# A change to a kernel

A Trainium2 kernel in raw Bass. Each change is traced through the code before it is run; then its result is given, and at the end why.

## The inputs

From the reference program:

~~~python
D_MODEL = 1024
BATCH = 1
SEQ = 256
DEPTH = 2
CHUNK = 64
Q_BLOCK = 128
EPS = 1e-6
N_A_LAYERS = DEPTH // 2
N_B_LAYERS = DEPTH - N_A_LAYERS
A_HEADS = 6
A_HEAD_DIM = 128
A_WIDTH = A_HEADS * A_HEAD_DIM
CONV_K = 4
B_HEADS = 6
QK_NOPE = 128
QK_ROPE = 64
V_HEAD = 128
Q_LORA = 256
KV_LORA = 256
B_WIDTH = B_HEADS * V_HEAD
ROPE_THETA = 10000.0
N_MEM = 256
MEM_HEADS = 4
MEM_HEAD_DIM = 64
MEM_WIDTH = MEM_HEADS * MEM_HEAD_DIM
D_FF = 2816
MIX_WIDTH = A_WIDTH + MEM_WIDTH
A_IN = 4 * A_WIDTH + 2 * A_HEADS + MEM_WIDTH
B_IN = Q_LORA + MEM_WIDTH
DEPTH_2 = 1
D_MIX = D_MODEL
W_POOL = D_MIX // 4
W_SCONV = D_MIX // 4
W_CONF = D_MIX // 4
W_ATTN = D_MIX // 4
POOL_WINDOWS = (2, 4, 8, 16)
N_POOL_GROUPS = len(POOL_WINDOWS)
POOL_GROUP = W_POOL // N_POOL_GROUPS
SCONV_K = 3
CONF_K = 31
N_HEADS = 4
HEAD_V = W_ATTN // N_HEADS
HEAD_QK = HEAD_V // 2
SPLIT_SIZES = (W_POOL, W_SCONV, W_SCONV, W_SCONV, W_CONF, W_CONF, W_ATTN, W_ATTN, W_ATTN)
D_IN = sum(SPLIT_SIZES)
def setup_inputs(seed=0):
    out = dict(first_inputs(seed))
    for name, value in second_inputs(seed + 1).items():
        if name != "x":
            out[name + "_2"] = value
    return out
def setup_inputs(seed=0):
    import zlib
    import numpy as np
    out = dict(_drawn_inputs(seed))
    spreads = {}
    factors = {'ffn1_norm': 3.597,
     'ffn2_norm': 4.316,
     'mem_norm': 8.0,
     'a_out_norm': 4.748,
     'b_q_norm': 8.0,
     'kv_in_norm': 8.0,
     'kv_lat_norm': 8.0,
     'conf_dw_b_2': 5.305,
     'conf_ln_g_2': 3.932,
     'conf_ln_b_2': 8.0,
     'q_norm_g_2': 4.413,
     'k_norm_g_2': 4.621,
     'lam_q2_2': 2.791,
     'lam_k2_2': 8.0,
     'subln_g_2': 3.512,
     'pool_scale_2': 2.743,
     'norm2_g_2': 3.075}
    for name, (base, spread) in spreads.items():
        noise = np.random.default_rng([zlib.crc32(name.encode()), seed]).standard_normal(out[name].shape)
        drawn = base * np.exp(spread * noise) if base else spread * noise
        out[name] = __import__('jax').numpy.asarray(drawn.astype(out[name].dtype))
    for name, factor in factors.items():
        out[name] = (out[name] * factor).astype(out[name].dtype)
    return out
~~~

## The kernel

This version passes the check below. Parts that the changes do not touch are left out, as marked.

~~~python
import concourse.bass as bass
from concourse import mybir
from contextlib import ExitStack
P = 128
SEQ = 256
TB = SEQ // P
D = 1024
KB = D // P
FF = 2816
CW = 256
STEPS = FF // CW
TILE = KB * CW
# ... lines 13 to 16 left out
HALF = 64
AH = 6
BH = 6
MH = 4
LEVELS = 6
# ... lines 22 to 48 left out
    at, where = 0, {}
# ... lines 50 to 54 left out
VERSIONS = ["ffn0", "ain", "mem", "out0", "ffn1", "ffn2", "bin", "out1", "ffn3", "in2", "out2", "ffn4"]
# ... lines 56 to 117 left out
    for part in IN2_ORDER:
# ... lines 119 to 124 left out
def program(nc, d, out):
# ... lines 126 to 133 left out
    version = {name: v for v, name in enumerate(VERSIONS)}
# ... lines 135 to 139 left out
    before = dict(zip(VERSIONS[1:], VERSIONS))
# ... lines 141 to 149 left out
    with ExitStack() as ctx:
        enter = ctx.enter_context
        def sb(name, shape, dt=f32):
            return enter(nc.sbuf_tensor(name, shape, dt))
        S = {n: enter(nc.semaphore(n)) for n in SEMS}
# ... lines 155 to 158 left out
        X = sb("x_res", [P, TB, D])
        T8 = sb("t8", [P, KB, SEQ])
# ... lines 161 to 174 left out
        SMALL = sb("small", [P, 256])
# ... lines 176 to 183 left out
        PS = enter(nc.psum_tensor("ps", [P, 8, 512], f32))
# ... lines 185 to 187 left out
        def con(name, a=0, n=None):
            lo, hi = CC[name]
            return CON[:, lo + a:(hi if n is None else lo + a + n)]
# ... lines 191 to 201 left out
        def bank(b, w=512):
            return PS[:, b, 0:w]
# ... lines 204 to 223 left out
        HW = TB * AH * HALF
        MT = G1[:, 0:HW].rearrange("p (a b) -> p a b", b=HALF)
        V0, ST = (area(Y0 + U + i * HW, AH, P) for i in range(2))
        AT = Y0 + 3 * U
# ... lines 228 to 231 left out
        LT = area(AT + 5 * HW, TB * AH, P)
        KSQ = area(AT + 5 * HW, AH, SEQ)
        XM, XT, P1 = (area(AT + (7 + i) * HW, TB * AH, HALF) for i in range(3))
# ... lines 235 to 334 left out
        def _(sp):
            for tb in range(TB):
                sp.dma_start(X[:, tb, 0:512], d["x"][tb * P:(tb + 1) * P, 0:512]).then_inc(S["x_loaded"], 16)
            sp.dma_start(RAW[:, 0, 0:TILE // 2], d["tiles"][0, :, 0:TILE // 2]).then_inc(S["w_first"], 16)
            sp.dma_start(RAW[:, 0, TILE // 2:], d["tiles"][0, :, TILE // 2:]).then_inc(w_loaded[0], 16)
            for tb in range(TB):
                sp.dma_start(X[:, tb, 512:], d["x"][tb * P:(tb + 1) * P, 512:]).then_inc(S["x_right"], 16)
# ... lines 342 to 345 left out
                sp.dma_start(RAW[:, n % RING, 0:w], d["tiles"][n, :, 0:w]).then_inc(w_loaded[n % RING], 16)
# ... lines 347 to 353 left out
        def _(act):
# ... lines 355 to 379 left out
            def norm(name):
                squares(X, MSV, x_ready(name))
                deviation(name)
            def operand_hi(name):
                act.wait_ge(S["tile_used"], last_use(name, 1))
                for p in range(4):
                    act.wait_ge(S["t8_ready"], 4 * t8_no[name] + p + 1)
                    nc.scalar.activation(XH[:, 2 * p:2 * p + 2, :], T8[:, 2 * p:2 * p + 2, :],
                                         ACT.Copy).then_inc(S["hi_ready"], 1)
            def turned_hi(name, u):
                half, tb = divmod(u, 2)
                if version[name]:
                    act.wait_ge(S["tile_used"], last_use(name, half))
                act.wait_ge(S["xt_ps"], 4 * turn_no[name] + u + 1)
                for k in range(4):
                    kb = 4 * half + k
# ... lines 396 to 402 stand in the diff
                        if tb == 0:
                            act.wait_ge(S["gu_ps"], STEPS * f + s + 1)
                        else:
                            act.wait_ge(S["tile_used"], n0 + 2 if s == 0 else n0 + 3 * s + 1)
                        if s == 0 and tb == 0 and name in SCALES:
                            act.wait_ge(S["norm_rs"], scale_no[name] + 1)
                        nc.scalar.activation(SG[:, tb, :], bank(gu_bank(s, tb), CW), ACT.Silu,
                                             scale=RSV[:, tb:tb + 1]).then_inc(S["sg_ready"], 1)
                def hidden_hi(s):
                    act.wait_ge(S["ht_ps"], STEPS * f + s + 1)
                    nc.scalar.activation(HH[:, 2 * (s % 2):2 * (s % 2) + 2, :], pairs(bank(6)), ACT.Copy).then_inc(S["h_hi"], 1)
                if name != "ffn0":
                    for u in range(4):
                        turned_hi(name, u)
                w_hi(n0 + 2)
                if first:
                    first()
# ... lines 420 to 426 stand in the diff
                    w_hi(n0 + 3 * s + 3)
                    if mid:
                        mid(s)
                    if s < STEPS - 1:
                        w_hi(n0 + 3 * s + 4)
                    hidden_hi(s)
                    if early:
                        early(s)
                w_hi(n0 + 3 * STEPS + 1)
# ... lines 436 to 438 left out
            nc.scalar.activation(TINY, con("ident", 0, 2), ACT.Copy)
# ... lines 440 to 451 left out
            def x_squares():
# ... lines 453 to 457 left out
                squares(X, MSV)
# ... lines 459 to 519 left out
            def values_out(r):
                act.wait_ge(S["vt_ps"], r + 1)
                for k in range(4):
                    tb, h = divmod(4 * r + k, AH)
# ... lines 524 to 526 left out
            def keys_out(r):
                act.wait_ge(S["vt_ps"], 5 - r)
                act.wait_ge(S["lvl_m"], 2 * LEVELS)
# ... lines 530 to 532 left out
                last.then_inc(S["vb_sb"], 1)
            def level_p1(s):
# ... lines 535 to 541 stand in the diff
            def mem_out(t):
                act.wait_ge(S["tile_used"], m0 + t + 1)
                dst = (MEM_K, MEM_V)[t % 2][t // 2]
                nc.scalar.activation(dst[:, :, :], pairs(bank(MEM_BANK[t])), ACT.Copy).then_inc(S["mem_evac"], 1)
            def m0_exp(u):
# ... lines 547 to 549 left out
                else:
                    act.wait_ge(S["act_ready"], 4 * version["mem"] + 4)
# ... lines 552 to 579 left out
            def heads_hi(k):
                tb, part = divmod(k, 2)
# ... lines 582 to 613 left out
            nc.scalar.activation(ED, PS[:, 7, 12:18], ACT.Exp).then_inc(S["gcol_sb"], 1)
# ... lines 615 to 633 left out
            nc.scalar.activation(SDK, PS[:, 7, 32:44], ACT.Sqrt, bias=EPS).then_inc(S["l2_sd"], 1)
# ... lines 635 to 641 left out
            nc.scalar.activation(LTS[0:HALF, :, :], LT[0:HALF, :, 0:HALF], ACT.Copy)
            nc.scalar.activation(LTS[HALF:P, :, :], LT[HALF:P, :, HALF:P], ACT.Copy).then_inc(S["lts_ready"], 1)
# ... lines 644 to 672 left out
            keys_out(1)
            act.wait_ge(S["ss_ps"], 2)
# ... lines 675 to 685 stand in the diff
                nc.scalar.activation(V0[:, 3 * hg:3 * hg + 3, :], heads(4 + hg), ACT.Copy).then_inc(S["vals_sb"], 1)
            m0_turned(1)
# ... lines 688 to 721 left out
                    nc.scalar.activation(SIN, ANG_S, ACT.Sin).then_inc(S["rope_tab"], 1)
                    nc.scalar.activation(COS, ANG_C, ACT.Sin).then_inc(S["rope_tab"], 1)
# ... lines 724 to 737 stand in the diff
                last = nc.scalar.activation(CK[:, tb, 2 * P + ROPE:], bank(7)[:, 2 * P:2 * P + ROPE], ACT.Copy, scale=r)
                link(last)
                nc.scalar.activation(CK[:, tb, 0:2 * P], bank(7, 2 * P), ACT.Copy, scale=r).then_inc(S["kv_sb"], 1)
            def kv_deviation():
# ... lines 742 to 768 stand in the diff
                elif s == 5:
# ... lines 770 to 788 stand in the diff
            n0 = tile0["bin"]
            norm("bin")
            act.wait_ge(S["tile_used"], n0 + 1)
            nc.scalar.activation(QM[:, :, :], PS[:, 5:7, 0:SEQ], ACT.Copy).then_inc(S["qm_ready"], 1)
# ... lines 793 to 946 left out
            def out2_hi(p):
                dst = HH[:, 2 * p:2 * p + 2, :] if p < 2 else XH[:, 4:6, :]
                j = 2 * OUT2_ORDER[p]
                nc.scalar.activation(dst, T8[:, j:j + 2, :], ACT.Copy).then_inc(S["hi_ready"], 1)
# ... lines 951 to 974 left out
            nc.scalar.activation(T8[:, 2:4, :], pairs(bank(3)), ACT.Copy).then_inc(S["mix_act"], 1)
# ... lines 976 to 1003 left out
        def _(dve):
# ... lines 1005 to 1009 left out
            def w_lo(n):
# ... lines 1011 to 1014 left out
                nc.vector.tensor_tensor(WL[:, n % RING, 0:w], RAW[:, n % RING, 0:w], WH[:, n % RING, 0:w],
                                        ALU.subtract).then_inc(S["w_split"], 1)
            def operand_lo_all(name):
                for p in range(4):
                    dve.wait_ge(S["hi_ready"], 4 * version[name] + p + 1)
                    nc.vector.tensor_tensor(XL[:, 2 * p:2 * p + 2, :], T8[:, 2 * p:2 * p + 2, :],
                                            XH[:, 2 * p:2 * p + 2, :], ALU.subtract).then_inc(S["act_ready"], 1)
            def turned_lo(name, u):
                half, tb = divmod(u, 2)
                dve.wait_ge(S["hi_ready"], 4 * version[name] + u + 1)
# ... lines 1025 to 1028 left out
                last.then_inc(S["act_ready"], 1)
# ... lines 1030 to 1042 left out
            def ffn(f, name, start, first=None, early=None):
                n0 = tile0[name]
                def hidden(s):
                    for tb in range(TB):
                        dve.wait_ge(S["sg_ready"], TB * (STEPS * f + s) + tb + 1)
                        nc.vector.scalar_tensor_tensor(out=HF[:, tb, :], in0=bank(gu_bank(s, tb))[:, CW:2 * CW],
                                                       scalar=RSV[:, tb:tb + 1], in1=SG[:, tb, :], op0=ALU.mult,
                                                       op1=ALU.mult).then_inc(S["h_raw"], 1)
                def hidden_lo(s):
                    dve.wait_ge(S["h_hi"], STEPS * f + s + 1)
                    half = slice(2 * (s % 2), 2 * (s % 2) + 2)
                    nc.vector.tensor_tensor(HL[:, half, :], pairs(bank(6)), HH[:, half, :], ALU.subtract).then_inc(S["h_ready"], 1)
                start()
                w_lo(n0 + 2)
                if first:
                    first()
                w_lo(n0 + 3)
                hidden(0)
                w_lo(n0 + 4)
                hidden_lo(0)
                for s in range(1, STEPS):
                    w_lo(n0 + 3 * s + 2)
                    hidden(s)
                    w_lo(n0 + 3 * s + 3)
                    if s < STEPS - 1:
                        w_lo(n0 + 3 * s + 4)
                    hidden_lo(s)
                    if early:
                        early(s)
# ... lines 1072 to 1123 left out
            ffn(0, "ffn0", ffn0_start, lambda: inverse("ffn0"), mem_normed)
# ... lines 1125 to 1135 left out
            def stacked(b, r=slice(0, P)):
                return PS[r, b, 0:AH * HALF].rearrange("p (a b) -> p a b", b=HALF)
# ... lines 1138 to 1149 left out
            def level_part(s, g):
                r = slice(AH * g, AH * g + AH)
                nc.vector.tensor_tensor(MT[:, r, :], LTS[:, r, :], over(con("level", s * HALF, HALF), AH), ALU.mult).then_inc(S["lvl_m"], 1)
            def next_part(s):
                for g in range(2):
                    dve.wait_ge(S["lvl_p1"], 2 * (s - 1) + g + 1)
                    if s == 1:
                        dve.wait_ge(S["lvl_xt"], g + 1)
                    level_part(s, g)
            def level_inverse(s):
                for g in range(2):
# ... lines 1161 to 1170 stand in the diff
                for k in range(4):
                    m = 4 * r + k
# ... lines 1173 to 1175 left out
            def m0_maxima(u):
                c = slice(2 * u, 2 * u + 2)
                dve.wait_ge(S["att_s"], u + 1)
                link(nc.vector.tensor_reduce(M0MX[:, c], pairs(bank(2 + u % 2)), axis=AX.X, op=ALU.max))
                nc.vector.tensor_scalar(M0NM[:, c], M0MX[:, c], -MEM_SCALE, None, ALU.mult).then_inc(S["att_nm"], 1)
            def out_sums(tb):
                for hg in range(2):
                    h = slice(6 * tb + 3 * hg, 6 * tb + 3 * hg + 3)
                    dve.wait_ge(S["o_sq"], 2 * tb + hg + 1)
                    last = nc.vector.tensor_reduce(OMS[:, h], OSQ[:, tb, 3 * hg * P:(3 * hg + 3) * P].rearrange("p (a b) -> p a b", b=P),
                                                   axis=AX.X, op=ALU.add)
# ... lines 1187 to 1202 left out
            def heads_lo(k):
                tb, part = divmod(k, 2)
# ... lines 1205 to 1241 left out
            for r in range(3):
                dve.wait_ge(S["rows_ps"], r + 4)
                dve.wait_ge(S["e_sb"], r + 1)
                for k in range(4):
                    m = 4 * r + k
                    last = nc.vector.scalar_tensor_tensor(out=LT[:, m, :], in0=bank(4 + r)[:, k * P:(k + 1) * P], scalar=RK[:, m:m + 1],
# ... lines 1248 to 1250 left out
            for r in range(3):
                dve.wait_ge(S["rows_ps"], r + 7)
                dve.wait_ge(S["mats_ready"], r + 4)
                v = LT[:, 4 * r:4 * r + 4, :]
# ... lines 1255 to 1259 left out
            for g in range(2):
                r = slice(AH * g, AH * g + AH)
                dve.wait_ge(S["lvl_m"], g + 1)
                nc.vector.tensor_tensor(XT[:, r, :], over(con("ident64"), AH), MT[:, r, :], ALU.subtract).then_inc(S["lvl_xt"], 1)
            for g in range(2):
                r = slice(AH * g, AH * g + AH)
                dve.wait_ge(S["lvl_p1"], g + 1)
                nc.vector.tensor_tensor(XM[:, r, :], over(con("ident64"), AH), stacked(4 + g), ALU.subtract).then_inc(S["lvl_x"], 1)
            next_part(1)
            w_lo(n0 + 14)
            conv(3)
# ... lines 1271 to 1289 stand in the diff
            level_inverse(5)
            m0_maxima(2)
            dve.wait_ge(S["lvl_p1"], 14)
            for g in range(2):
                dve.wait_ge(S["lvl_zt"], 2 * (LEVELS - 1) + g + 1)
                nc.vector.tensor_scalar(LT[0:HALF, AH * g:AH * g + AH, HALF:P], stacked(6 + g, slice(0, HALF)), -1.0, None,
# ... lines 1296 to 1328 left out
            dve.wait_ge(S["hi_ready"], 4 * version["out0"] + 1)
            nc.vector.tensor_tensor(HL[:, 0:2, :], pairs(bank(0)), HH[:, 0:2, :], ALU.subtract).then_inc(S["act_ready"], 1)
            w_lo(n0 + 19)
            dve.wait_ge(S["hi_ready"], 4 * version["out0"] + 2)
            heads_lo(0)
            heads_lo(1).then_inc(S["act_ready"], 1)
            dve.wait_ge(S["hi_ready"], 4 * version["out0"] + 3)
            heads_lo(2).then_inc(S["act_ready"], 1)
            dve.wait_ge(S["hi_ready"], 4 * version["out0"] + 4)
            heads_lo(3).then_inc(S["act_ready"], 1)
# ... lines 1339 to 1341 left out
            def angles():
                dve.wait_ge(S["pos_loaded"], 16)
                link(nc.vector.tensor_copy(ANG, POSI))
                link(nc.vector.tensor_scalar(ANG, ANG, con("inv_freq"), None, ALU.mult))
                link(nc.vector.tensor_scalar(TURN, ANG, 1.0 / (2 * PI), ROUND, ALU.mult, ALU.add))
                link(nc.vector.tensor_scalar(TURN, TURN, -ROUND, None, ALU.add))
                for part in TWO_PI:
                    link(nc.vector.scalar_tensor_tensor(out=ANG, in0=TURN, scalar=-part, in1=ANG, op0=ALU.mult, op1=ALU.add))
# ... lines 1350 to 1354 left out
            ffn(1, "ffn1", lambda: after_pairs("out0", "ffn1"), lambda: inverse("ffn1"), lambda s: angles() if s == 1 else None)
            def kv_early(s):
# ... lines 1357 to 1360 left out
                        last = nc.vector.tensor_scalar(CK[:, tb, 0:2 * P], CK[:, tb, 0:2 * P], KRC[:, tb:tb + 1], None, ALU.mult)
                    last.then_inc(S["lat_f"], 1)
# ... lines 1363 to 1369 stand in the diff
                    nc.vector.tensor_tensor(KRZ[HALF:P, 1, :], KR[HALF:P, :], ROT[HALF:P, 0, :], ALU.add).then_inc(S["rope_done"], 1)
            ffn(2, "ffn2", lambda: after_ffn("ffn1", "ffn2"), lambda: inverse("ffn2"), kv_early)
            after_ffn("ffn2", "bin")
# ... lines 1373 to 1386 left out
            def m1_maxima(u):
                c = slice(2 * u, 2 * u + 2)
                dve.wait_ge(S["att_s"], MH + u + 1)
                link(nc.vector.tensor_reduce(M0MX[:, c], pairs(bank(5 - 2 * (u % 2))), axis=AX.X, op=ALU.max))
# ... lines 1391 to 1396 left out
            def ml_maxima(u):
                b = bank(5 - u % 2)
                dve.wait_ge(S["att_s"], 2 * MH + u + 1)
                link(nc.vector.memset(b[0:HALF, :].rearrange("p (a b) -> p a b", b=SEQ)[:, :, HALF:P], NEG))
                mx = ml(0, u, 3)
                link(nc.vector.tensor_reduce(mx, b[:, 0:3 * P].rearrange("p (a b) -> p a b", b=P), axis=AX.X, op=ALU.max))
# ... lines 1403 to 1411 left out
            def ml_lo(u):
                if u % 2:
                    dve.wait_ge(S["hi_ready"], 4 * version["out1"] + 2 + u // 2)
                else:
                    dve.wait_ge(S["att_hi"], u // 2 + 1)
                nc.vector.tensor_tensor(XL[:, u, :], bank(7, SEQ), XH[:, u, :], ALU.subtract).then_inc(S["act_ready" if u % 2 else "att_lo"], 1)
# ... lines 1418 to 1452 left out
            dve.wait_ge(S["hi_ready"], 4 * version["out1"] + 1)
            nc.vector.tensor_tensor(XL[:, 6:8, :], pairs(bank(7)), XH[:, 6:8, :], ALU.subtract).then_inc(S["act_ready"], 1)
# ... lines 1455 to 1479 left out
            def mixer_early(s):
                if s == 1:
# ... lines 1482 to 1486 left out
                    nc.vector.tensor_reduce(LAMS, LAMP[:, :, :], axis=AX.X, op=ALU.add).then_inc(S["lam_prod"], 1)
# ... lines 1488 to 1497 left out
            for tb in range(TB):
                nc.vector.tensor_tensor(T8T[:, tb, :], X[:, tb, :], G1[:, :], ALU.mult).then_inc(S["y_ready"], 1)
# ... lines 1500 to 1508 left out
            for tb in range(TB):
                nc.vector.tensor_scalar(X[:, tb, :], T8T[:, tb, :], MS1[:, tb:tb + 1], None, ALU.mult).then_inc(S["x_scaled"], 1)
# ... lines 1511 to 1565 left out
            for tb in range(TB):
                dve.wait_ge(S["qk_sq"], tb + 1)
                nc.vector.tensor_reduce(QSS[:, 16 * tb:16 * tb + 16], QSQ[:, tb, :].rearrange("p (a b) -> p a b", b=32),
                                        axis=AX.X, op=ALU.add).then_inc(S["qk_red"], 1)
# ... lines 1570 to 1583 left out
            def out2_lo(p):
                dve.wait_ge(S["hi_ready"], 4 * version["out2"] + p + 1)
# ... lines 1586 to 1588 left out
                nc.vector.tensor_tensor(lo[:, k, :], T8[:, j:j + 2, :], hi[:, k, :], ALU.subtract).then_inc(S["act_ready"], 1)
# ... lines 1590 to 1619 left out
            nc.vector.tensor_tensor(T8[:, 2:4, :], T8[:, 2:4, :], SC_, ALU.mult).then_inc(S["sconv_ready"], 1)
# ... lines 1621 to 1641 left out
            dve.wait_ge(S["hi_ready"], 4 * version["out2"] + 4)
            nc.vector.scalar_tensor_tensor(out=XL[:, 6:8, :], in0=pairs(bank(6)), scalar=SUBG[:, 0:1], in1=XH[:, 6:8, :],
                                           op0=ALU.mult, op1=ALU.subtract).then_inc(S["act_ready"], 1)
# ... lines 1645 to 1649 left out
        def _(pe):
            def f32mm(o, w, a, start=True, stop=True):
                return nc.tensor.matmul(o, w, a, start=start, stop=stop, skip_group_check=True)
# ... lines 1653 to 1660 left out
                    last = nc.tensor.transpose(bank(2 * tb + half)[:, k * P:(k + 1) * P], X[:, tb, kb * P:(kb + 1) * P], con("ident"))
# ... lines 1662 to 1672 left out
            def operand(name, kb):
                if name in TURNED and kb % 4 == 0:
                    pe.wait_ge(S["act_ready"], 4 * version[name] + kb // 2 + 2)
                elif name is not None and kb % 2 == 0:
                    pe.wait_ge(S["act_ready"], 4 * version[name] + kb // 2 + 1)
# ... lines 1678 to 1688 left out
            def opening_by_feature(name, n, outs):
                v = 4 * version[name]
                tile_ready(n)
                for g in range(2):
# ... lines 1693 to 1701 left out
                    pe.wait_ge(S["act_ready"], v + 2 * g + 2)
# ... lines 1703 to 1727 left out
            def ffn(f, name, after=None, extra=None, more=None):
                n0 = tile0[name]
                def gate_up(s, g):
                    n = (n0 if s == 0 else n0 + 3 * s - 1) + g
                    tile_ready(n)
                    for tb in range(TB):
                        if s >= 2 and g == 0:
                            pe.wait_ge(S["h_raw"], TB * (STEPS * f + s - 1) + tb + 1)
                        if s == 0:
                            pe.wait_ge(S["act_ready"], 4 * version[name] + 2 * g + tb + 1)
# ... lines 1738 to 1742 left out
                def opening(g):
# ... lines 1744 to 1757 left out
                    for tb in range(TB):
                        pe.wait_ge(S["act_ready"], v + tb)
# ... lines 1760 to 1766 left out
                def starting(g):
# ... lines 1768 to 1784 left out
                    for tb in range(TB):
                        pe.wait_ge(S["act_ready"], 2 * g + tb + 1)
# ... lines 1787 to 1850 left out
            def out_pairs(name, t, us, first, closing=None):
# ... lines 1852 to 1854 left out
                for u in us:
# ... lines 1856 to 1859 left out
                    if name == "out0":
                        pe.wait_ge(S["act_ready"], 4 * version[name] + (1 if t == 0 else 2 if tb == 0 else 4 if p == 2 else 3))
                    else:
                        pe.wait_ge(S["act_ready"], 4 * version[name] + t + 1)
# ... lines 1864 to 1888 left out
            def queries_decays(g):
                n = n0 + g
                tile_ready(n)
                for tb in range(TB):
                    t = slice(tb * P, (tb + 1) * P)
                    pe.wait_ge(S["hi_ready"], 4 * version["ain"] + 2 * g + tb + 1)
# ... lines 1895 to 1900 left out
                for tb in range(TB):
                    t = slice(tb * P, (tb + 1) * P)
                    pe.wait_ge(S["act_ready"], 4 * version["ain"] + 2 * g + tb + 1)
# ... lines 1904 to 1950 left out
            def col(b, k, w=P):
                return bank(b)[:, k * w:(k + 1) * w]
            def decay_sums():
# ... lines 1954 to 1957 left out
                f32mm(PS[:, 7, 2 * AH:3 * AH], con("after"), GG[:, 0:AH]).then_inc(S["gcol_ps"], 1)
# ... lines 1959 to 1988 left out
            def turn_values(r):
# ... lines 1990 to 1992 left out
                elif r == 1:
# ... lines 1994 to 1996 left out
                for k in range(4):
                    tb, h = divmod(4 * r + k, AH)
                    last = nc.tensor.transpose(col(VT_BANK[r], k), Yv[:, h, tb * P:(tb + 1) * P], con("ident"))
                last.then_inc(S["vt_ps"], 1)
            def turn_keys(r):
                pe.wait_ge(S["qd_ready"], 3 - r)
                for h in range(4 * r, min(4 * r + 4, AH)):
# ... lines 2004 to 2008 left out
                    last = nc.tensor.transpose(col(r, h - 4 * r), Yk[:, h, 0:P], con("ident"))
                last.then_inc(S["vt_ps"], 1)
            def query_products(r):
# ... lines 2012 to 2014 left out
                elif r == 1:
# ... lines 2016 to 2019 left out
                for k in range(4):
                    tb, h = divmod(4 * r + k, AH)
                    t = slice(tb * P, (tb + 1) * P)
                    if r == 2:
                        length(QSQ0, 1, SEQ, 2 * k)
                        length(QSQ0, 1, SEQ, 2 * k + 1)
# ... lines 2026 to 2067 stand in the diff
                elif u == 1:
                    pe.wait_ge(S["gate_sb"], 2)
# ... lines 2070 to 2075 left out
            def m0_turn(u):
# ... lines 2077 to 2082 left out
                for kb in range(TB):
                    for q in range(TB):
                        last = nc.tensor.transpose(bank(1)[:, kb * SEQ + q * P:kb * SEQ + (q + 1) * P],
                                                   M0S[u % 2][:, q, kb * P:(kb + 1) * P], con("ident"))
# ... lines 2087 to 2098 left out
            def first_values(hg):
                if hg == 0:
                    pe.wait_ge(S["xtf_diag"], 1)
                    pe.wait_ge(S["xtf_low"], 1)
                    pe.wait_ge(S["lvl_p1sb"], 12)
# ... lines 2104 to 2137 left out
            def turn_heads(tb):
                if tb == 0:
                    pe.wait_ge(S["os_sb"], 2)
                for part in range(2):
                    pe.wait_ge(S["og_ready"], 2 * tb + part + 1)
                    for h in range(4 * part, 4 + 2 * part):
                        last = nc.tensor.transpose(col((6 if tb == 0 else 4) + part, h % 4), OG[:, tb, h * P:(h + 1) * P], con("ident"))
# ... lines 2145 to 2152 left out
            for b in range(2):
                for tb in range(TB):
                    last = nc.tensor.transpose(bank(7)[:, b * SEQ + tb * P:b * SEQ + (tb + 1) * P], QMT[:, tb, b * P:(b + 1) * P], con("ident"))
# ... lines 2156 to 2185 left out
            turn_group(4)
            group(5, 0, 1)
# ... lines 2188 to 2214 stand in the diff
            m0_scores(3)
            m0_values(0)
# ... lines 2217 to 2239 left out
            for b in range(2):
                for tb in range(TB):
                    last = nc.tensor.transpose(bank(0)[:, b * SEQ + tb * P:b * SEQ + (tb + 1) * P], OM[:, tb, b * P:(b + 1) * P], con("ident"))
# ... lines 2243 to 2246 left out
            turn_heads(1)
            for t in range(3):
# ... lines 2249 to 2262 stand in the diff
                for kb in range(KB):
                    last = f32mm(bank(7, 2 * P + ROPE), T8[:, kb, tb * P:(tb + 1) * P], KVD[:, kb, :], kb == 0, kb == KB - 1)
                last.then_inc(S["kv_ps"], 1)
            def kv_turn_rope():
                pe.wait_ge(S["kv_sb"], 6)
                for tb in range(TB):
                    last = nc.tensor.transpose(bank(7)[:, tb * P:(tb + 1) * P], CK[:, tb, 2 * P:], con("ident"))
                last.then_inc(S["kv_ps"], 1)
            def kv_swap():
                pe.wait_ge(S["kv_sb"], 7)
                f32mm(bank(7, SEQ), con("swap"), KR).then_inc(S["kv_ps"], 1)
            def kv_turn_latent():
                pe.wait_ge(S["lat_f"], 1)
                pe.wait_ge(S["rope_done"], 1)
                for b in range(2):
                    for tb in range(TB):
                        last = nc.tensor.transpose(bank(7)[:, b * SEQ + tb * P:b * SEQ + (tb + 1) * P], CK[:, tb, b * P:(b + 1) * P], con("ident"))
                last.then_inc(S["kv_ps"], 1)
            def kv_keys(j):
                pe.wait_ge(S["kv_sb"], 8 + j)
# ... lines 2283 to 2286 left out
                last.then_inc(S["kv_ps"], 1)
            def kv_values(j):
                pe.wait_ge(S["kv_sb"], 11 + j)
# ... lines 2290 to 2292 left out
                else:
                    for tb in range(TB):
                        for kb in range(2):
                            last = f32mm(bank(7)[:, tb * SEQ:(tb + 1) * SEQ], LAT[:, kb, tb * P:(tb + 1) * P],
# ... lines 2297 to 2304 stand in the diff
                    kv_turn_rope()
                elif s == 5:
# ... lines 2307 to 2318 stand in the diff
                elif s in (5, 6):
                    kv_keys(2 * s - 10)
                elif s == 7:
                    kv_values(1)
            ffn(2, "ffn2", "bin", kv_extra, kv_more)
# ... lines 2324 to 2333 left out
            def latent_lengths():
                pe.wait_ge(S["lat_sq"], 1)
                for tb in range(TB):
                    for b in range(2):
                        last = f32mm(PS[:, 4, tb:tb + 1], LSQ[:, b, tb * P:(tb + 1) * P], con("ones", 0, 1), b == 0, b == 1)
# ... lines 2339 to 2353 left out
            def swap(j):
                pe.wait_ge(S["uq_evac"], (2, 4, 6)[j])
                f32mm(bank((1, 4, 1)[j])[:, SEQ:], con("swap"), QR[:, j, :]).then_inc(S["uq_ps"], 1)
# ... lines 2357 to 2394 left out
                    last = nc.tensor.transpose(bank(6)[:, i * P:(i + 1) * P], MLE[u % 3][:, i * P:(i + 1) * P], con("ident"))
                last.then_inc(S["att_t"], 1)
            def ml_values(u):
# ... lines 2398 to 2400 left out
                else:
                    pe.wait_ge(S["act_ready"], 4 * version["out1"] + 1 + u // 2)
# ... lines 2403 to 2440 left out
                    last = nc.tensor.transpose(bank(7)[:, b * SEQ + tb * P:b * SEQ + (tb + 1) * P], OM1[:, tb, b * P:(b + 1) * P], con("ident"))
# ... lines 2442 to 2490 left out
                    last = nc.tensor.transpose(bank(6)[:, i * P:(i + 1) * P], DF_S[u % 2][:, 0, i * P:(i + 1) * P], con("ident"))
# ... lines 2492 to 2555 left out
                        last = nc.tensor.transpose(bank(6)[:, b * SEQ + tb * P:b * SEQ + (tb + 1) * P], CN[:, tb, b * P:(b + 1) * P], con("ident"))
# ... lines 2557 to 2559 left out
            def out2(p, units):
                n = tile0["out2"] + p
                if 0 in units:
                    tile_ready(n)
                    pe.wait_ge(S["act_ready"], 4 * version["out2"] + p + 1)
# ... lines 2565 to 2600 left out
            for b in range(2):
                for tb in range(TB):
                    last = nc.tensor.transpose(bank(6)[:, b * SEQ + tb * P:b * SEQ + (tb + 1) * P], OT[:, tb, b * P:(b + 1) * P], con("ident"))
            last.then_inc(S["mix_ps"], 1)
            out2(3, range(4))
            ffn(4, "ffn4", "end")
        @block.gpsimd
        def _(pool):
# ... lines 2609 to 2611 left out
                ins.then_inc(S["pool_step"], 1)
                pool.wait_ge(S["pool_step"], step[0])
# ... lines 2614 to 2620 stand in the diff
            pool.dma_start(bass.AP(bias_rows, 0, [[ROW + 1, P], [2 * SEQ, MH], [1, 2 * SEQ]]), BROW).then_inc(S["bias_dma"], 16)
            pool.wait_ge(S["bias_dma"], 16)
# ... lines 2623 to 2701 left out
~~~

## The check

Each version is built for the chip and then run in the instruction-level simulator with its race detector on. The run must end, and the outputs must be finite and agree with the reference within bounds. A version can fail by a data race, a semaphore race, a deadlock, NaN or inf, wrong values, a read of memory that it has not written, or a refusal by the build. The simulator fills memory that was never written with NaN and refuses most reads of bytes that still belong to an earlier tile.

## Change 1, to the kernel above

~~~diff
--- before.py
+++ after.py
@@ -396,7 +396,7 @@
                     last = nc.scalar.activation(XH[:, kb, tb * P:(tb + 1) * P], bank(2 * tb + half)[:, k * P:(k + 1) * P],
                                                 ACT.Copy, scale=gain(name, kb))
                 last.then_inc(S["hi_ready"], 1)
-            def ffn(f, name, first=None, early=None, mid=None):
+            def ffn(f, name, first=None, early=None, mid=None, still=None):
                 n0 = tile0[name]
                 def gate(s):
                     for tb in range(TB):
@@ -420,7 +420,11 @@
                 w_hi(n0 + 3)
                 gate(0)
                 w_hi(n0 + 4)
+                if still:
+                    still(0)
                 hidden_hi(0)
+                if still:
+                    still(1)
                 for s in range(1, STEPS):
                     w_hi(n0 + 3 * s + 2)
                     gate(s)
@@ -535,7 +539,7 @@
                 for g in range(2):
                     act.wait_ge(S["lvl_p1"], 2 * s + g + 1)
                     if s > 1:
-                        act.wait_ge(S["lvl_zt"], 2 * (s - 2) + g + 1)
+                        act.wait_ge(S["lvl_z"], 2 * (s - 2) + g + 1)
                     r = slice(HALF, P) if s == LEVELS else slice(0, P)
                     nc.scalar.activation(P1[r, 6 * g:6 * g + 6, :], PS[r, 4 + g, 0:6 * HALF].rearrange("p (a b) -> p a b", b=HALF),
                                          ACT.Copy).then_inc(S["lvl_p1sb"], 1)
@@ -675,11 +679,12 @@
             nc.scalar.activation(SDQ, PS[:, 1, SEQ:SEQ + 12], ACT.Copy).then_inc(S["l2_sd"], 1)
             keys_out(0)
             level_p1(6)
+            act.wait_ge(S["lvl_zt"], 2 * LEVELS - 2)
+            for r in (slice(0, HALF), slice(HALF, P)):
+                last = nc.scalar.activation(LT[r, :, r].rearrange("p (g k) c -> p g k c", g=2),
+                                            PS[r, 6:8, 0:AH * HALF].rearrange("p g (k c) -> p g k c", c=HALF), ACT.Copy)
+            last.then_inc(S["xtf_diag"], 1)
             m0_turned(0)
-            act.wait_ge(S["lvl_xt"], 12)
-            act.wait_ge(S["lvl_p1"], 14)
-            nc.scalar.activation(LT[0:HALF, :, 0:HALF], XT[0:HALF, :, :], ACT.Copy)
-            nc.scalar.activation(LT[HALF:P, :, HALF:P], XT[HALF:P, :, :], ACT.Copy).then_inc(S["xtf_diag"], 1)
             m0_exp(2)
             for hg in range(2):
                 act.wait_ge(S["vals_ps"], hg + 1)
@@ -724,14 +729,14 @@
             ffn(1, "ffn1", lambda: norm("ffn1"), sines)
             def kv_turned(u):
                 half, tb = divmod(u, 2)
-                act.wait_ge(S["kv_ps"], u + 1)
+                act.wait_ge(S["act_ready"], 4 * version["ffn2"] + u + 1)
                 for k in range(4):
                     kb = 4 * half + k
-                    last = nc.scalar.activation(T8[:, kb, tb * P:(tb + 1) * P], bank(7)[:, k * P:(k + 1) * P], ACT.Copy,
+                    last = nc.scalar.activation(T8[:, kb, tb * P:(tb + 1) * P], bank(2 * tb + half)[:, k * P:(k + 1) * P], ACT.Copy,
                                                 scale=par("kv_in_norm", kb, 1))
                 last.then_inc(S["kv_sb"], 1)
             def kv_down(tb):
-                act.wait_ge(S["kv_ps"], 5 + tb)
+                act.wait_ge(S["kv_ps"], 1 + tb)
                 r = RSV[:, tb:tb + 1]
                 nc.scalar.activation(CK[:, tb, 0:2 * P], bank(7, 2 * P), ACT.Square, scale=r, accum_out=KSS[:, tb:tb + 1])
                 nc.scalar.activation(CK[:, tb, 2 * P:2 * P + ROPE], bank(7)[:, 2 * P:2 * P + ROPE], ACT.Copy, scale=r)
@@ -742,27 +747,28 @@
                 act.wait_ge(S["kv_sb"], 6)
                 nc.scalar.activation(KSS, KSS, ACT.Sqrt, bias=EPS, scale=1.0 / (2 * P)).then_inc(S["lat_sd"], 1)
             def kv_rope():
-                act.wait_ge(S["kv_ps"], 7)
+                act.wait_ge(S["kv_ps"], 3)
                 nc.scalar.activation(KR, bank(7, SEQ), ACT.Copy).then_inc(S["kv_sb"], 1)
             def kv_latent():
-                act.wait_ge(S["kv_ps"], 9)
+                act.wait_ge(S["kv_ps"], 5)
                 for b in range(2):
                     last = nc.scalar.activation(LAT[:, b, :], bank(7)[:, b * SEQ:(b + 1) * SEQ], ACT.Copy, scale=par("kv_lat_norm", b, 1))
                 last.then_inc(S["kv_sb"], 1)
             def kv_keys(j):
-                act.wait_ge(S["kv_ps"], 10 + j)
+                act.wait_ge(S["kv_ps"], 6 + j)
                 nc.scalar.activation(KN[:, 2 * j:2 * j + 2, :], pairs(bank(7)), ACT.Copy).then_inc(S["kv_sb"], 1)
             def kv_values(j):
-                act.wait_ge(S["kv_ps"], 13 + j)
+                act.wait_ge(S["kv_ps"], 9 + j)
                 if j < 2:
                     dst, src = VM[:, j, 0:4, :].rearrange("p a b -> p (a b)"), bank(7)
                 else:
                     dst, src = VM[:, :, 4:6, :].rearrange("p a b c -> p a (b c)"), pairs(bank(7))
                 nc.scalar.activation(dst, src, ACT.Copy).then_inc(S["kv_sb"], 1)
+            def kv_still(part):
+                kv_turned(2 * part)
+                kv_turned(2 * part + 1)
             def kv_mid(s):
-                if s <= 2:
-                    kv_turned(2 * s - 2)
-                elif s == 3:
+                if s == 3:
                     kv_down(0)
                 elif s == 4:
                     kv_rope()
@@ -770,19 +776,17 @@
                     kv_latent()
                 elif s == 6:
                     kv_keys(1)
-                elif s <= 8:
+                elif 7 <= s <= 8:
                     kv_values(2 * s - 14)
             def kv_early(s):
-                if s <= 2:
-                    kv_turned(2 * s - 1)
-                elif s == 3:
+                if s == 3:
                     kv_down(1)
                     kv_deviation()
                 elif s in (5, 6):
                     kv_keys(2 * s - 10)
                 elif s == 7:
                     kv_values(1)
-            ffn(2, "ffn2", lambda: norm("ffn2"), kv_early, kv_mid)
+            ffn(2, "ffn2", lambda: norm("ffn2"), kv_early, kv_mid, kv_still)
             for u in range(4):
                 turned_hi("bin", u)
             w_hi(tile0["bin"] + 2)
@@ -1161,10 +1165,10 @@
                     r = slice(AH * g, AH * g + AH)
                     dve.wait_ge(S["lvl_z"], 2 * (s - 1) + g + 1)
                     nc.vector.tensor_tensor(XM[:, r, :], XM[:, r, :], stacked(4 + g), ALU.subtract).then_inc(S["lvl_x"], 1)
+            def level_turned(s):
                 for g in range(2):
-                    r = slice(AH * g, AH * g + AH)
                     dve.wait_ge(S["lvl_zt"], 2 * (s - 1) + g + 1)
-                    nc.vector.tensor_tensor(XT[:, r, :], XT[:, r, :], stacked(6 + g), ALU.subtract).then_inc(S["lvl_xt"], 1)
+                    nc.vector.tensor_copy(XT[:, AH * g:AH * g + AH, :], stacked(6 + g)).then_inc(S["lvl_xt"], 1)
             def query_decay(r):
                 dve.wait_ge(S["qkt_ps"], r + 1)
                 dve.wait_ge(S["mats_ready"], r + 4)
@@ -1271,19 +1275,23 @@
             next_part(2)
             level_inverse(1)
             w_lo(n0 + 15)
+            level_turned(1)
             conv(4)
             next_part(3)
             operand_lo_all("mem")
             level_inverse(2)
             w_lo(n0 + 16)
+            level_turned(2)
             next_part(4)
             level_inverse(3)
             w_lo(n0 + 17)
             next_part(5)
+            level_turned(3)
             query_decay(0)
             level_inverse(4)
             query_decay(1)
             m0_maxima(0)
+            level_turned(4)
             m0_maxima(1)
             query_decay(2)
             w_lo(n0 + 18)
@@ -1363,7 +1371,7 @@
                 if s == 4:
                     link(nc.vector.memset(KRZ, 0.0))
                     dve.wait_ge(S["rope_tab"], 2)
-                    dve.wait_ge(S["kv_ps"], 8)
+                    dve.wait_ge(S["kv_ps"], 4)
                     nc.vector.tensor_tensor(ROT[:, 0, :], SIN, bank(7, SEQ), ALU.mult)
                     link(nc.vector.tensor_tensor(KR, KR, COS, ALU.mult))
                     nc.vector.tensor_tensor(KRZ[0:HALF, 0, :], KR[0:HALF, :], ROT[0:HALF, 0, :], ALU.add)
@@ -2026,42 +2034,58 @@
                     last = f32mm(col(QKT_BANK[r], k), Yk[:, h, t], Yq[:, h, t])
                 last.then_inc(S["qkt_ps"], 1)
             HALVES = (slice(0, HALF), slice(HALF, P))
+            CROSS = ((0, 0), (1, 1), (0, 1), (1, 0))
+            def small(b, r, k):
+                return PS[HALVES[r], b, k * HALF:(k + 1) * HALF]
             def level_first(s):
                 for g in range(2):
                     if s < LEVELS:
                         pe.wait_ge(S["lvl_m"], 2 * s + g + 1)
                     if s:
                         pe.wait_ge(S["lvl_x"], 2 * (s - 1) + g + 1)
-                    for k in range(AH):
-                        m = AH * g + k
-                        if s == LEVELS:
-                            last = f32mm(PS[HALF:P, 4 + g, k * HALF:(k + 1) * HALF], LT[0:HALF, m, HALF:P], XM[0:HALF, m, :])
-                            continue
-                        for r in HALVES:
-                            last = f32mm(PS[r, 4 + g, k * HALF:(k + 1) * HALF], MT[r, m, :], XM[r, m, :] if s else con("ident64")[r, :])
+                    for q in range(AH // 2):
+                        for c, e in CROSS:
+                            k, m, r = 2 * q + e, AH * g + 2 * q + e, HALVES[c]
+                            if s == LEVELS:
+                                if c == 0:
+                                    last = f32mm(small(4 + g, 1, k), LT[0:HALF, m, HALF:P], XM[0:HALF, m, :])
+                            elif s == 0:
+                                last = f32mm(small(4 + g, c, k), MT[r, m, :], con("ident64")[r, :])
+                            elif s == 1:
+                                last = f32mm(small(4 + g, c, k), MT[r, m, :], XM[r, m, :])
+                            else:
+                                last = f32mm(small(4 + g, e, 2 * q + c), MT[r, m, :], XM[r, m, :])
                     last.then_inc(S["lvl_p1"], 1)
+            def level_turn(s):
+                for g in range(2):
+                    for q in range(AH // 2):
+                        if s < LEVELS - 1:
+                            x = XM[:, AH * g + 2 * q:AH * g + 2 * q + 2, :].rearrange("p a b -> p (a b)")
+                            last = nc.tensor.transpose(bank(6 + g)[:, q * P:(q + 1) * P], x, con("ident"))
+                        else:
+                            for c, e in CROSS:
+                                k, r = 2 * q + e, HALVES[c]
+                                last = f32mm(small(6 + g, c, k), XM[r, AH * g + k, :], con("ident64")[r, :])
+                    last.then_inc(S["lvl_zt"], 1)
             def level_second(s):
                 if s == 1:
                     pe.wait_ge(S["vb_sb"], 2)
                 for g in range(2):
                     pe.wait_ge(S["lvl_p1sb"], 2 * (s - 1) + g + 1)
-                    pe.wait_ge(S["lvl_xt"], 2 * (s - 1) + g + 1)
                     if s == LEVELS:
+                        pe.wait_ge(S["xtf_diag"], 1)
                         for k in range(AH):
                             m = AH * g + k
-                            last = f32mm(PS[0:HALF, 6 + g, k * HALF:(k + 1) * HALF], P1[HALF:P, m, :], XT[HALF:P, m, :])
+                            last = f32mm(small(6 + g, 0, k), P1[HALF:P, m, :], LT[HALF:P, m, HALF:P])
                         last.then_inc(S["lvl_zt"], 1)
                         continue
-                    for k in range(AH):
-                        for r in HALVES:
-                            m = AH * g + k
-                            last = f32mm(PS[r, 4 + g, k * HALF:(k + 1) * HALF], XT[r, m, :], P1[r, m, :])
+                    pe.wait_ge(S["lvl_xt"], 2 * (s - 1) + g + 1)
+                    for q in range(AH // 2):
+                        for c, e in CROSS:
+                            k = 2 * q + e
+                            r, m = (HALVES[c], AH * g + k) if s == 1 else (HALVES[e], AH * g + 2 * q + c)
+                            last = f32mm(small(4 + g, c, k), XT[r, m, :], P1[r, m, :])
                     last.then_inc(S["lvl_z"], 1)
-                    for k in range(AH):
-                        for r in HALVES:
-                            m = AH * g + k
-                            last = f32mm(PS[r, 6 + g, k * HALF:(k + 1) * HALF], P1[r, m, :], XT[r, m, :])
-                    last.then_inc(S["lvl_zt"], 1)
             def m0_scores(u):
                 if u == 0:
                     pe.wait_ge(S["mem_evac"], 2)
@@ -2188,27 +2212,32 @@
             level_second(1)
             group(5, 1, 0)
             level_first(2)
+            level_turn(1)
             turn_values(2)
             group(5, 1, 1)
             level_second(2)
             memory(0, 0)
             level_first(3)
+            level_turn(2)
             memory(0, 1)
             level_second(3)
             memory(1, 0)
             level_first(4)
+            level_turn(3)
             query_products(0)
             memory(1, 1)
             level_second(4)
             query_products(1)
             m0_scores(0)
             level_first(5)
+            level_turn(4)
             m0_scores(1)
             query_products(2)
             turn_keys(1)
             level_second(5)
             turn_keys(0)
             level_first(6)
+            level_turn(5)
             m0_turn(0)
             m0_scores(2)
             level_second(6)
@@ -2249,14 +2278,6 @@
                 out_pairs("out0", t, range(4), t == 0).then_inc(S["tile_used"], 1)
             out_pairs("out0", 3, range(4), False, "ffn1")
             ffn(1, "ffn1", "ffn2")
-            def kv_turn(u):
-                half, tb = divmod(u, 2)
-                if u:
-                    pe.wait_ge(S["kv_sb"], u)
-                for k in range(4):
-                    kb = 4 * half + k
-                    last = nc.tensor.transpose(bank(7)[:, k * P:(k + 1) * P], X[:, tb, kb * P:(kb + 1) * P], con("ident"))
-                last.then_inc(S["kv_ps"], 1)
             def kv_down(tb):
                 pe.wait_ge(S["kv_loaded"], 32)
                 pe.wait_ge(S["kv_sb"], 4 + tb)
@@ -2297,8 +2318,8 @@
                                          KVU[:, kb, (BH + 4) * P:], kb == 0, kb == 1)
                 last.then_inc(S["kv_ps"], 1)
             def kv_extra(s):
-                if s <= 2:
-                    kv_turn(2 * s - 2)
+                if s == 1:
+                    pe.wait_ge(S["kv_sb"], 4)
                 elif s == 3:
                     kv_down(0)
                 elif s == 4:
@@ -2307,12 +2328,10 @@
                     kv_turn_latent()
                 elif s == 6:
                     kv_keys(1)
-                elif s <= 8:
+                elif 7 <= s <= 8:
                     kv_values(2 * s - 14)
             def kv_more(s):
-                if s <= 2:
-                    kv_turn(2 * s - 1)
-                elif s == 3:
+                if s == 3:
                     kv_down(1)
                 elif s == 4:
                     kv_swap()
@@ -2614,7 +2633,7 @@
             pool.wait_ge(S["tile_used"], ends["out0"])
             pool.dma_start(KVD, d["w_dkv"].rearrange("p (a b) -> p a b", b=2 * P + ROPE)).then_inc(S["kv_loaded"], 16)
             pool.dma_start(KVU, d["w_ukv"].rearrange("p (a b) -> p a b", b=2 * BH * P)).then_inc(S["kv_loaded"], 16)
-            pool.wait_ge(S["kv_ps"], 15)
+            pool.wait_ge(S["kv_ps"], 11)
             pool.dma_start(RELB[:, :], d["rel_bias"]).then_inc(S["table_loaded"], 16)
             pool.dma_start(TABLE, d["rel_table"]).then_inc(S["table_loaded"], 16)
             pool.wait_ge(S["bias_row"], MH)
~~~

### Trace

1. Hunks in order.
- ACT `ffn` gains `still`, called before and after `hidden_hi(0)`.
- `level_p1` waits on `lvl_z` instead of `lvl_zt`.
- The `LT` diagonal comes from banks 6 and 7 instead of `XT`, and before `m0_turned(0)`.
- `kv_turned` reads banks 0 to 3 instead of bank 7. `kv_ps` targets fall by 4, and `kv_still` replaces trips 1 and 2 of `kv_mid`/`kv_early`.
- DVE `level_inverse` loses its `XT` update. `level_turned` copies banks 6 and 7 to `XT` for s = 1 to 4.
- The DVE rope wait goes from 8 to 4.
- PE gets `CROSS`, `small`, a new `level_first`, `level_turn` and `level_second`, and the calls to them.
- PE loses `kv_turn`; `kv_extra(1)` waits `kv_sb` 4. The pool wait goes from 15 to 11.

2. Layout of the turn. `level_turn(s)` transposes XM blocks 2q and 2q+1 as [128,128]. Output row half e, column half c is the transpose of XM's block (half c, matrix 2q+e). After the copy, XT[half e, 2q+c] holds it.
`level_first` for s = 2 to 5 writes `small(4 + g, e, 2 * q + c)` from MT and XM at half c, matrix 2q+e, so P1[half e, 2q+c] holds M·X for that same block. `level_second` uses `(HALVES[e], AH * g + 2 * q + c)` for both operands and writes `small(4 + g, c, k)` with k = 2q+e, XM's own layout. For g=0, q=1, c=1, e=0: the P1 product goes to half 0, index 3; XT is read at half 0, index 3; the result lands in half 1, matrix 2. The indices agree.

3. Does s=1 match? XT is still ident - MT in plain layout, P1 is plain, and `level_second(1)` takes half c, matrix k. At s=6 P1 is written in half 1 at k, and `level_second(6)` reads `P1[HALF:P, m, :]` with `LT[HALF:P, m, HALF:P]`. `level_turn(5)` uses matmuls by `ident64` with output half c, matrix k, so it gives plain-layout transposes. The ACT copy views both sides as p, 2, 6, 64. This closes.

4. Counts.
- `lvl_zt`: turns 1 to 5 give 2, 4, 6, 8, 10, and `level_second(6)` gives 12. `level_turned(1)` waits 1, 2; `level_turned(4)` waits 7, 8; ACT waits 10; the DVE final waits are 11 and 12.
- `lvl_xt`: the first inverse gives 2 and turned 1 to 4 give 10. `level_second(5)` waits 9, 10. The removed wait for 12 has no printed user left.
- `lvl_z`: `level_second(5)` reaches 10. `level_p1(6)` waits 9, 10, exactly the last reads of P1.

All are met.

5. Overwrites in banks 6 and 7. Could `level_turn(2)` overtake the DVE reads of turn 1? `level_second(2)` waited `lvl_xt` 4, which `level_turned(1)` raises. Likewise `level_second(5)` waits 10 before `level_turn(5)`. `level_second(6)` waits `xtf_diag`, raised on the second ACT copy; the ScalarE queue is strict FIFO, so both reads precede it. `level_turn(1)` follows `level_second(1)`, whose `vb_sb` wait formerly protected the first write there.

6. Overwrites in SBUF. XM is rewritten by `level_inverse(s+1)` after `lvl_z` from `level_second(s+1)`, behind `level_turn(s)` on PE. XT is rewritten by `level_turned(s)` after turn s, itself behind `level_second(s)`. The LT diagonal is disjoint from `LT[0:HALF, m, HALF:P]`, read by `level_first(6)`; the older diagonal was read by ACT for LTS, and that read's `lts_ready` comes back to ACT through DVE's `lvl_m` and PE's `lvl_p1`, which `level_p1` waits for. The lost `lvl_p1` 14 wait remains inside `level_p1(6)`.

7. Can the order lock? DVE `level_turned(1)` needs `level_first(2)`, whose `lvl_m` comes from `next_part(2)`, printed before. `level_turned(3)` sits after `next_part(5)`. That needs `level_first(4)`, whose M values come from `next_part(4)` and its X from `level_inverse(3)`, both earlier. `level_second(4)` then runs before `level_inverse(4)`. `m0_maxima(0)` needs `m0_scores(0)`, before `level_first(5)` on PE; `m0_maxima(1)` follows `level_turned(4)`. At the end ACT raises `xtf_diag` before `m0_turned(0)`, so the PE wait is not circular on printed lines.

8. Row tiles. In the middle levels `(1, 1)` then `(0, 1)` makes `level_first` write one bank's column half 1 from row tiles 1 and 0 in succession. `level_second` does so with roles exchanged. Is this a PSUM conflict? The Trainium skill's PSUM page says different row tiles writing one bank and quadrant can raise a collision on silicon. The TensorE page says matmuls start and complete in program order, yet tiles overlap. No semaphore separates these writes. The columns are disjoint, so no byte race exists; a simulator that orders PE by its queue accepts them, and one that models this collision would object. This risk stays open, and no value changes otherwise.

9. FP32 transpose legality: input [128,128] contiguous, `ident` 128 wide, output 3·128 = 384 columns in one bank. The DVE copy is PSUM fp32 to SBUF. The ACT copy has one PSUM input spanning two banks, as the `PS[:, 5:7, 0:SEQ]` read elsewhere does. Legal.

10. FFN2. `turned_hi` reads `bank(2 * tb + half)` at k·128, the transposes of X, and `kv_turned` now reads those with the same k and tb. Its `act_ready` target 4v+u+1 is the DVE `turned_lo(u)` finish, so the DVE read of that bank has ended. u = 0 to 3 covers all 8 kb × 2 tb of T8 and raises `kv_sb` to 4.

11. Do the down projections overwrite banks 0 to 3 first? `still(1)` comes after `hidden_hi(0)`, so `h_hi` alone is no guard; `pe.wait_ge(S["kv_sb"], 4)` in `kv_extra(1)` is. The PE placement of `extra(1)` relative to the first down product and hidden transpose is left out. The old `extra(1)` wrote bank 7 with no wait of its own, which fits a position after the s=0 hidden turn. Nothing printed contradicts the guard.

12. `kv_ps`: down gives 1, 2; rope 3; swap 4; latent 5; keys 6 to 8; values 9 to 11. ACT waits 1+tb, 3, 5, 6+j, 9+j; DVE waits 4; pool waits 11. `elif 7 <= s <= 8` keeps s=1, 2 out of the values. At s=3 `kv_down(0)` waits `kv_sb` 4, after the bank 7 work of step 0. All agree.

13. Weighing: counts, layouts and reuse close. The riskiest new access is the ACT read of banks 0 to 3 around `hidden_hi(0)`, closed by the `kv_sb` 4 wait. The row-tile succession of step 8 is the main remaining doubt, then the unprinted place of `extra(1)`. The forecast is a pass.

Verdict before the run: it passes the check (chance of passing: 77 in 100).

### Result

The version failed with a data race.

~~~text
PsumBankConflict: PSUM bank conflict (core 0): PE WRITE(ps) and the earlier PE WRITE(ps) both use PSUM bank 4, partitions 64-95, and nothing orders them: the earlier instruction is PE instruction #1381 and engine PE is only synchronized with PE instructions through #1355. PSUM collision: two Tensor Engine matmuls from different row tiles (stationary operands at SBUF partitions 64 and 0, tiling mode 64x64) write the same PSUM bank quadrant (partitions 64-127 and 64-127) without ordering. The PE array runs different row tiles of one tiling mode concurrently; on trn2 this is NRT error 1004 (PSUM_COLLISION) at 4 or more fp32 columns per matmul and silently wrong sums at 1-2 columns.
Prior Instruction I-5532 :  PE Matmult out=[dt.float32@ps_set+264256:[[4096, 64], [1, 64]]] in=[dt.float32@arena_set+1109848:[[17152, 64], [1, 64]], dt.float32@final_gain_set+65600:[[1024, 64], [1, 64]]] start_tensor_calc=True stop_tensor_calc=True tile_size=(64, 64) tile_position=(64, 64) 
Current Instruction I-5533 :  PE Matmult out=[dt.float32@ps_set+264192:[[4096, 64], [1, 64]]] in=[dt.float32@arena_set+12120:[[17152, 64], [1, 64]], dt.float32@final_gain_set+64:[[1024, 64], [1, 64]]] start_tensor_calc=True stop_tensor_calc=True tile_size=(64, 64) tile_position=(0, 64) 
~~~

## Trying a fix

Step 8 found it. Elements 264256 and 264192 are bank 4, half 1, indices 1 and 0: `level_first(2)`'s CROSS entries `(1, 1)` and `(0, 1)`, from row tiles 64 and 0. Both middle-level products need a completion wait between straight and crossing blocks.

~~~diff
--- before.py
+++ after.py
@@ -153,4 +153,5 @@
             return enter(nc.sbuf_tensor(name, shape, dt))
         S = {n: enter(nc.semaphore(n)) for n in SEMS}
+        S["row_tile_done"] = enter(nc.semaphore("row_tile_done"))
         w_loaded = [S["w_loaded0"], S["w_loaded1"], S["w_loaded2"]]
         RAW = sb("w_raw", [P, RING, TILE])
@@ -2036,4 +2037,10 @@
             HALVES = (slice(0, HALF), slice(HALF, P))
             CROSS = ((0, 0), (1, 1), (0, 1), (1, 0))
+            PASSES = [(i, q) for i in range(2) for q in range(AH // 2)]
+            parted = [0]
+            def apart(last):
+                parted[0] += 1
+                last.then_inc(S["row_tile_done"], 1)
+                pe.wait_ge(S["row_tile_done"], parted[0])
             def small(b, r, k):
                 return PS[HALVES[r], b, k * HALF:(k + 1) * HALF]
@@ -2044,6 +2051,8 @@
                     if s:
                         pe.wait_ge(S["lvl_x"], 2 * (s - 1) + g + 1)
-                    for q in range(AH // 2):
-                        for c, e in CROSS:
+                    for i, q in PASSES:
+                        if i and q == 0 and 1 < s < LEVELS:
+                            apart(last)
+                        for c, e in CROSS[2 * i:2 * i + 2]:
                             k, m, r = 2 * q + e, AH * g + 2 * q + e, HALVES[c]
                             if s == LEVELS:
@@ -2081,6 +2090,8 @@
                         continue
                     pe.wait_ge(S["lvl_xt"], 2 * (s - 1) + g + 1)
-                    for q in range(AH // 2):
-                        for c, e in CROSS:
+                    for i, q in PASSES:
+                        if i and q == 0 and s > 1:
+                            apart(last)
+                        for c, e in CROSS[2 * i:2 * i + 2]:
                             k = 2 * q + e
                             r, m = (HALVES[c], AH * g + k) if s == 1 else (HALVES[e], AH * g + 2 * q + c)
~~~

Each bank now takes all straight blocks, then PE waits for their completion, then the crossing ones. Within either pass an output half has one row tile; successive uses of a bank are already ordered through `lvl_p1sb` and `lvl_x`. The wait counts only PE's own earlier increments, 16 in all, so it cannot lock. Existing counts and layouts stay. Remaining risks are room for one more semaphore and a hidden second fault around the unprinted place of `extra(1)`. Chance of passing: 83 in 100.

The patched version passed the check.

The patched version passed, though not on a chip: the PE wait separates row tiles in each bank, a cure. `level_second`'s half of the patch was never tested alone. "Both middle-level products need a completion wait" is too strict: giving each row tile its own bank would do too. The pass also covers the guess about the unprinted place of `extra(1)`.

## Why change 1 failed

The Trainium skill's PSUM page gives the rule: software must synchronise matmuls from different row tiles of one tiling mode that write the same bank and quadrant, even in disjoint columns.

Below the last level, the original loops wrote `PS[r, 4 + g, ...]` from operands in the same `r`, so each row tile kept to its own partitions.

A chip would be harmed: the page measured error 1004 at four or more fp32 columns per matmul, and these have 64.

The trace in hindsight. Step 8 found the succession but left it open with "a simulator that orders PE by its queue accepts them". That was assumed. In-order start and completion does not separate row tiles. The index `small(4 + g, e, 2 * q + c)` beside operands at `HALVES[c]`, with no wait between, settled it before the run.

Step 13 then named the ACT reads of banks 0 to 3 as the riskiest access and ranked a certain conflict as a doubt.

Step 8 was also loose on `level_second`, whose row tile is `HALVES[e]`. Its `(1, 1)` and `(0, 1)` share row tile 64. The clash there is `(0, 0)` against `(0, 1)` in half 0, and `(1, 1)` against `(1, 0)` in half 1. No run reported it, since the check stopped earlier; the patched version separates those pairs as well.

In step 4 the first two `lvl_xt` increments come from the `ident64` minus `MT` subtraction, not from an inverse level.

To carry over. When a matmul's output partitions no longer follow its operand partitions, list row tile, bank and quadrant for each matmul in the batch. Writes from two row tiles of one tiling mode to one bank quadrant need a wait for completion or an explicit drain between them, or outputs in separate banks or quadrants, whatever the columns and the PE queue order.
